# A change to a kernel

A Trainium2 kernel in Tile for eight cores. Each change is traced through the code before it is run; then its result is given, and at the end why.

## The inputs

From the reference program:

~~~python
D_MODEL = 1024
BATCH = 1
SEQ = 512
DEPTH = 1
PLE_DIM = 256
SSD_WIDTH = D_MODEL // 2
ATT_WIDTH = D_MODEL - SSD_WIDTH
MIX_WIDTH = SSD_WIDTH + ATT_WIDTH
SSD_HEAD_DIM = 64
SSD_HEADS = SSD_WIDTH // SSD_HEAD_DIM
SSD_GROUPS = 2
SSD_STATE = 128
SSD_CONV = 4
SSD_CHUNK = 128
SSD_CONV_CH = SSD_WIDTH + 2 * SSD_GROUPS * SSD_STATE
SSD_NORM_EPS = 1e-5
ATT_HEAD_DIM = 64
ATT_HEADS = ATT_WIDTH // (2 * ATT_HEAD_DIM)
Q_BLOCK = 128
SUBLN_EPS = 1e-5
OFF_Z = 0
OFF_XBC = OFF_Z + SSD_WIDTH
OFF_DT = OFF_XBC + SSD_CONV_CH
OFF_Q = OFF_DT + SSD_HEADS
OFF_K = OFF_Q + ATT_WIDTH
OFF_V = OFF_K + ATT_WIDTH
IN_PROJ = OFF_V + ATT_WIDTH
N_EXPERTS = 32
TOP_K = 4
D_EXPERT = D_MODEL
SWIGLU_LIMIT = 7.0
SWIGLU_ALPHA = 1.702
EXPERT_BLOCK = 128
NORM_EPS = 1e-6
kernel_name = 'hybrid_ssd_diffattn_moe_ple'
~~~

The reference program's inputs, by name, type and shape, before any split over the cores:

~~~text
x: bfloat16 [1, 512, 1024]
p: bfloat16 [1, 1, 512, 256]
g_mix: bfloat16 [1, 1024]
w_in: bfloat16 [1, 1024, 3080]
conv_w: bfloat16 [1, 4, 1024]
conv_b: bfloat16 [1, 1024]
dt_bias: bfloat16 [1, 8]
a_log: bfloat16 [1, 8]
d_skip: bfloat16 [1, 8]
ssd_norm_w: bfloat16 [1, 512]
lam_q1: bfloat16 [1, 64]
lam_k1: bfloat16 [1, 64]
lam_q2: bfloat16 [1, 64]
lam_k2: bfloat16 [1, 64]
subln_w: bfloat16 [1, 128]
w_out: bfloat16 [1, 1024, 1024]
g_ffn: bfloat16 [1, 1024]
w_router: bfloat16 [1, 1024, 32]
b_router: bfloat16 [1, 32]
w_up: bfloat16 [1, 32, 1024, 2048]
b_up: bfloat16 [1, 32, 2048]
w_down: bfloat16 [1, 32, 1024, 1024]
b_down: bfloat16 [1, 32, 1024]
g_ple: bfloat16 [1, 1024]
w_ple_gate: bfloat16 [1, 1024, 1024]
w_ple_proj: bfloat16 [1, 256, 1024]
g_final: bfloat16 [1024]
~~~

## The kernel

This version passes the check below.

~~~python
import numpy as np
import ml_dtypes
import concourse.bass as bass
from concourse import mybir
ALL = ("core_a", "core_b", "hbm")
F32 = mybir.dt.float32
BF = mybir.dt.bfloat16
ACT = mybir.ActivationFunctionType
OP = mybir.AluOpType
AX = mybir.AxisListType
GROUPS = [list(range(8))]
NEG = -1.0e30
def input_shard_spec():
    return {
        "p": (None, None, ALL, None),
        "w_up": (None, ALL, None, None),
        "b_up": (None, ALL, None),
        "w_down": (None, ALL, None, None),
        "dt_bias": (None, ALL),
        "a_log": (None, ALL),
        "d_skip": (None, ALL),
    }
def _consts():
    i = np.arange(128)
    ident = np.eye(128)
    tri = (i[:, None] <= i[None, :]).astype(np.float64)
    tris = (i[:, None] < i[None, :]).astype(np.float64)
    ones = np.ones((128, 128))
    neg = np.where(i[:, None] <= i[None, :], 0.0, NEG)
    iota1 = np.broadcast_to(i[None, :] + 1.0, (128, 128))
    pair = (i[:, None] % 64 == i[None, :] % 64).astype(np.float64)
    p = i % 64
    r, ii = p // 32, p % 32
    xx = np.arange(160)
    maskw = np.where(xx[None, :] <= (64 * r + ii + 32)[:, None], 0.0, NEG)
    id2 = (i[:, None] % 64 == np.arange(64)[None, :]).astype(np.float64)
    parts = dict(ident=ident, tri=tri, tris=tris, ones=ones, neg=neg, iota1=iota1, pair=pair, maskw=maskw, id2=id2)
    off, o = {}, 0
    for k, v in parts.items():
        off[k] = (o, o + v.shape[1])
        o += v.shape[1]
    return np.concatenate(list(parts.values()), axis=1).astype(ml_dtypes.bfloat16), off
def kernel(tc, ins, outs):
    nc = tc.nc
    out = outs[0]
    V, S, G, T, SY = nc.vector, nc.scalar, nc.gpsimd, nc.tensor, nc.sync
    ds = bass.ds
    ctab, coff = _consts()
    cdram = nc.inline_tensor(ctab, name="ctab")
    cpool = tc.sbuf_pool(name="cpool", bufs=1)
    C = cpool.__enter__()
    wpool = tc.sbuf_pool(name="wpool", bufs=1)
    W = wpool.__enter__()
    psp = tc.psum_pool(name="psp", bufs=1)
    PP = psp.__enter__()
    def ps(dt=F32):
        return PP.tile([128, 512 if dt == F32 else 1024], dt, name="ps", tag="ps", bufs=8)
    spid = SY.partition_id()
    ct = C.tile([128, ctab.shape[1]], BF, name="ct")
    def cc_(k):
        a, b = coff[k]
        return ct[:, a:b]
    ident = cc_("ident")
    smix = tc.sbuf_pool(name="smix", bufs=1)
    M = smix.__enter__()
    sp1 = tc.sbuf_pool(name="sp1", bufs=1)
    P1 = sp1.__enter__()
    x = ins["x"][0]
    x_sb = P1.tile([128, 4, 1024], BF, name="x_sb")
    for a in range(4):
        SY.dma_start(out=x_sb[:, a, :], in_=x[a * 128:(a + 1) * 128, :])
    S.dma_start(out=ct[:], in_=cdram[:, :])
    rows = C.tile([24, 128], BF, name="rows")
    V.memset(rows[:], 0.0)
    S.dma_start(out=rows[0:8, :], in_=ins["g_mix"][0].rearrange("(k p) -> k p", p=128))
    w_in = ins["w_in"][0].rearrange("(k p) n -> p k n", p=128)
    w_sb = P1.tile([128, 8, 769], BF, name="w_sb")
    segs = [
        (128, 256, 1024 + (spid // 4) * 128),
        (256, 384, 1280 + (spid // 4) * 128),
        (0, 64, 512 + spid * 64),
        (64, 128, spid * 64),
        (768, 769, 1536 + spid),
        (640, 768, 2568 + (spid // 2) * 128),
        (512, 640, 2056 + (spid // 2) * 128),
        (384, 512, 1544 + (spid // 2) * 128),
    ]
    with nc.allow_non_contiguous_dma(reason="column slices"):
        for lo, hi, off in segs:
            SY.dma_start(out=w_sb[:, :, lo:hi], in_=w_in[:, :, ds(off, hi - lo)])
    cw, cb = ins["conv_w"][0], ins["conv_b"][:, :]
    SY.dma_start(out=rows[8:12, :], in_=cw[:, ds(512 + (spid // 4) * 128, 128)])
    SY.dma_start(out=rows[12:13, :], in_=cb[:, ds(512 + (spid // 4) * 128, 128)])
    SY.dma_start(out=rows[13:17, :], in_=cw[:, ds(768 + (spid // 4) * 128, 128)])
    SY.dma_start(out=rows[17:18, :], in_=cb[:, ds(768 + (spid // 4) * 128, 128)])
    SY.dma_start(out=rows[18:22, 0:64], in_=cw[:, ds(spid * 64, 64)])
    SY.dma_start(out=rows[22:23, 0:64], in_=cb[:, ds(spid * 64, 64)])
    hv = C.tile([128, 3], BF, name="hv")
    for j, nm in enumerate(("dt_bias", "a_log", "d_skip")):
        S.dma_start(out=hv[:, j:j + 1], in_=ins[nm][0:1, :].partition_broadcast(128) if False else ins[nm][:, :].broadcast_to([128, 1]))
    lamr = C.tile([128, 4, 64], BF, name="lamr")
    for j, nm in enumerate(("lam_q1", "lam_k1", "lam_q2", "lam_k2")):
        S.dma_start(out=lamr[:, j, :], in_=ins[nm][:, :].broadcast_to([128, 64]))
    wu_t, wd_t = [None] * 4, [None] * 4
    def load_wu(e):
        wu_t[e] = W.tile([128, 8, 2048], BF, name="wu", tag="wu", bufs=3)
        src = ins["w_up"][0][e].rearrange("(k p) n -> p k n", p=128)
        for k in range(0, 8, 2):
            SY.dma_start(out=wu_t[e][:, k:k + 2, :], in_=src[:, k:k + 2, :])
    def load_wd(e):
        wd_t[e] = W.tile([128, 8, 1024], BF, name="wd", tag="wd", bufs=2)
        src = ins["w_down"][0][e].rearrange("(k p) n -> p k n", p=128)
        for k in range(0, 8, 4):
            SY.dma_start(out=wd_t[e][:, k:k + 4, :], in_=src[:, k:k + 4, :])
    load_wu(0)
    load_wd(0)
    load_wu(1)
    rows2 = C.tile([40, 256], BF, name="rows2")
    V.memset(rows2[:], 0.0)
    S.dma_start(out=rows2[0:32, :], in_=ins["b_up"][0].rearrange("e (m x) -> (e m) x", x=256))
    rows3 = C.tile([32, 128], BF, name="rows3")
    V.memset(rows3[:], 0.0)
    S.dma_start(out=rows3[0:8, :], in_=ins["g_ple"][0].rearrange("(k p) -> k p", p=128))
    S.dma_start(out=rows3[8:16, :], in_=ins["g_ffn"][0].rearrange("(k p) -> k p", p=128))
    S.dma_start(out=rows3[16:17, :], in_=ins["subln_w"][:, :])
    S.dma_start(out=rows3[17:25, 0:64], in_=ins["ssd_norm_w"][0].rearrange("(k p) -> k p", p=64))
    gf_b = C.tile([128, 512], BF, name="gf_b")
    x_own = C.tile([128, 512], BF, name="x_own")
    gfin2 = ins["g_final"].rearrange("(o d) -> o d", o=1)
    for h in range(2):
        hs = slice(64 * h, 64 * h + 64)
        fs = slice(512 * h, 512 * h + 512)
        S.dma_start(out=gf_b[hs, :], in_=ins["g_ffn"][:, fs].broadcast_to([64, 512]))
        SY.dma_start(out=x_own[hs, :], in_=x[ds(spid * 64, 64), fs])
    wr = C.tile([128, 8, 32], BF, name="wr")
    S.dma_start(out=wr[:], in_=ins["w_router"][0].rearrange("(k p) n -> p k n", p=128))
    br_b = C.tile([64, 32], BF, name="br_b")
    S.dma_start(out=br_b[:], in_=ins["b_router"][:, :].broadcast_to([64, 32]))
    nhalf = C.tile([128, 8], F32, name="nhalf")
    V.memset(nhalf[:], -0.5)
    trif = C.tile([128, 128], F32, name="trif")
    G.tensor_copy(trif[:], cc_("tri"))
    pairf = C.tile([128, 128], F32, name="pairf")
    G.tensor_copy(pairf[:], cc_("pair"))
    def rstd(dst, src, n, eps, parts, cols):
        tmp = M2.tile([128, 8], F32, name="rstd_tmp", tag="rstd_tmp", bufs=2)
        V.tensor_scalar(tmp[0:parts, 0:cols], src, 1.0 / n, eps, OP.mult, OP.add)
        G.tensor_tensor(out=dst, in0=tmp[0:parts, 0:cols], in1=nhalf[0:parts, 0:cols], op=OP.pow)
    M2 = C
    rT = C.tile([128, 24], F32, name="rT")
    pt = ps(BF)
    T.transpose(pt[:, 0:24], rows[:], ident[0:24, 0:24])
    V.tensor_copy(rT[:], pt[:, 0:24])
    cwh = C.tile([128, 15], F32, name="cwh")
    V.tensor_scalar_mul(cwh[:], rT[:, 8:23], 0.5)
    r3T = C.tile([128, 32], F32, name="r3T")
    pt = ps(BF)
    T.transpose(pt[:, 0:32], rows3[:], ident[0:32, 0:32])
    V.tensor_copy(r3T[:], pt[:, 0:32])
    bupT = C.tile([128, 2, 32], F32, name="bupT")
    pt = ps(BF)
    r2v = rows2[:].rearrange("r (p i) -> r i p", i=2)
    for i in range(2):
        T.transpose(pt[:, i * 32:i * 32 + 32], r2v[0:32, i, :], ident[0:32, 0:32])
    V.tensor_copy(bupT[:].rearrange("p i c -> p (i c)"), pt[:, 0:64])
    ss = C.tile([128, 4], F32, name="ss")
    rr = C.tile([128, 4], F32, name="rr")
    xT = P1.tile([128, 8, 512], BF, name="xT")
    tps = [ps(BF) for _ in range(4)]
    for a in range(4):
        junk = M.tile([128, 1024], BF, name="junk", tag="junk", bufs=1)
        if a % 2 == 0:
            S.activation(junk[:], x_sb[:, a, :], ACT.Square, accum_out=ss[:, a:a + 1])
        else:
            V.scalar_tensor_tensor(out=junk[:], in0=x_sb[:, a, :], scalar=1.0, in1=x_sb[:, a, :], op0=OP.mult, op1=OP.mult, accum_out=ss[:, a:a + 1])
        rstd(rr[:, a:a + 1], ss[:, a:a + 1], 1024, 1e-6, 128, 1)
        V.tensor_scalar_mul(x_sb[:, a, :], x_sb[:, a, :], rr[:, a:a + 1])
        for k in range(8):
            o = (k % 2) * 512 + a * 128
            T.transpose(tps[k // 2][:, o:o + 128], x_sb[:, a, k * 128:(k + 1) * 128], ident)
    for k in range(8):
        src = tps[k // 2][:, (k % 2) * 512:(k % 2) * 512 + 512]
        if k % 2 == 0:
            V.tensor_scalar_mul(xT[:, k, :], src, rT[:, k:k + 1])
        else:
            S.activation(xT[:, k, :], src, ACT.Copy, scale=rT[:, k:k + 1])
    def proj(lo, hi):
        p_ = ps()
        for k in range(8):
            T.matmul(p_[0:hi - lo, :], w_sb[:, k, lo:hi], xT[:, k, :], start=(k == 0), stop=(k == 7))
        return p_
    def conv(p_, parts, c0, nm):
        acc = M.tile([128, 512], F32, name="acc_" + nm, tag="cacc", bufs=2)
        th = M.tile([128, 512], F32, name="th_" + nm, tag="cth", bufs=2)
        o = M.tile([parts, 512], BF, name="cv_" + nm)
        S.activation(acc[0:parts, :], p_[0:parts, :], ACT.Identity, scale=cwh[0:parts, c0 + 3:c0 + 4], bias=cwh[0:parts, c0 + 4:c0 + 5])
        for s in (1, 2, 3):
            V.scalar_tensor_tensor(out=acc[0:parts, s:512], in0=p_[0:parts, 0:512 - s], scalar=cwh[0:parts, c0 + 3 - s:c0 + 4 - s], in1=acc[0:parts, s:512], op0=OP.mult, op1=OP.add)
        S.activation(th[0:parts, :], acc[0:parts, :], ACT.Tanh)
        V.scalar_tensor_tensor(out=o[:], in0=th[0:parts, :], scalar=1.0, in1=acc[0:parts, :], op0=OP.add, op1=OP.mult)
        return o
    vps = [ps(), ps()]
    for a in range(4):
        o_ = vps[a // 2][:, (a % 2) * 129:(a % 2) * 129 + 129]
        for k in range(8):
            T.matmul(o_, xT[:, k, a * 128:(a + 1) * 128], w_sb[:, k, 640:769], start=(k == 0), stop=(k == 7))
    v_sb = M.tile([128, 4, 128], BF, name="v_sb")
    dtr = M.tile([128, 4], F32, name="dtr")
    for i in range(2):
        pv = vps[i][:, 0:258].rearrange("p (a n) -> p a n", n=129)
        V.tensor_scalar(dtr[:, 2 * i:2 * i + 2], pv[:, :, 128], hv[:, 0:1], None, OP.add)
        S.copy(v_sb[:, 2 * i:2 * i + 2, :], pv[:, :, 0:128])
    nabs = M.tile([128, 4], F32, name="nabs")
    V.scalar_tensor_tensor(out=nabs[:], in0=dtr[:], scalar=-1.0, in1=dtr[:], op0=OP.mult, op1=OP.min)
    e1 = M.tile([128, 4], F32, name="e1")
    S.activation(e1[:], nabs[:], ACT.Exp)
    al = M.tile([128, 1], F32, name="al")
    S.activation(al[:], hv[:, 1:2], ACT.Exp)
    l1 = M.tile([128, 4], F32, name="l1")
    S.activation(l1[:], e1[:], ACT.Ln, bias=1.0)
    dt = M.tile([128, 4], F32, name="dt")
    V.scalar_tensor_tensor(out=dt[:], in0=dtr[:], scalar=0.0, in1=l1[:], op0=OP.max, op1=OP.add)
    adt = M.tile([128, 4], F32, name="adt")
    V.tensor_scalar(adt[:], dt[:], al[:], -1.0, OP.mult, OP.mult)
    pB = proj(128, 256)
    pC = proj(256, 384)
    pX = proj(0, 128)
    BT = conv(pB, 128, 0, "B")
    CT = conv(pC, 128, 5, "C")
    XTc = conv(pX, 64, 10, "X")
    thz_ = M.tile([128, 512], F32, name="thz", tag="cth", bufs=2)
    thz = thz_[0:64, :]
    S.activation(thz, pX[64:128, :], ACT.Tanh, scale=0.5)
    zc_ = M.tile([128, 512], F32, name="zc", tag="cacc", bufs=2)
    zc = zc_[0:64, :]
    S.copy(zc, pX[64:128, :])
    sz2 = M.tile([64, 512], F32, name="sz2")
    G.tensor_scalar(sz2[:], thz, 1.0, None, OP.add)
    G.tensor_tensor(out=sz2[:], in0=sz2[:], in1=zc, op=OP.mult)
    pa = ps()
    T.matmul(pa[:, 0:4], trif[:], adt[:], start=True, stop=True)
    nacum = M.tile([128, 4], F32, name="nacum")
    V.tensor_scalar_mul(nacum[:], pa[:, 0:4], -1.0)
    adtB = M.tile([128, 4, 128], F32, name="adtB")
    V.tensor_copy(adtB[:], adt[:].unsqueeze(2).to_broadcast([128, 4, 128]))
    pAb = ps()
    for c in range(4):
        T.matmul(pAb[:, c * 128:(c + 1) * 128], adtB[:, c, :], trif[:], start=(c == 0), stop=True, skip_group_check=True)
    eA = M.tile([128, 512], BF, name="eA")
    S.activation(eA[:], pAb[:], ACT.Exp)
    dec = M.tile([128, 4], F32, name="dec")
    alast = M.tile([128, 4], F32, name="alast")
    V.tensor_copy(alast[:], pAb[:].rearrange("p (c l) -> p c l", l=128)[:, :, 127])
    V.tensor_add(dec[:], alast[:], nacum[:])
    S.activation(dec[:], dec[:], ACT.Exp)
    dl = M.tile([128, 4], F32, name="dl")
    S.activation(dl[:], alast[:], ACT.Exp)
    for c in range(4):
        T.matmul(pAb[:, c * 128:(c + 1) * 128], ident, cc_("neg"), start=False, stop=True, skip_group_check=True)
    LT = M.tile([128, 512], BF, name="LT")
    for c in range(4):
        S.activation(LT[:, c * 128:(c + 1) * 128], pAb[:, c * 128:(c + 1) * 128], ACT.Exp, bias=nacum[:, c:c + 1])
    pCB = ps()
    for c in range(4):
        cs = slice(c * 128, (c + 1) * 128)
        T.matmul(pCB[:, cs], BT[:, cs], CT[:, cs], start=True, stop=True)
    MT = M.tile([128, 512], BF, name="MT")
    V.tensor_tensor(out=MT[:], in0=pCB[:], in1=LT[:], op=OP.mult)
    CP = M.tile([128, 512], BF, name="CP")
    V.tensor_tensor(out=CP[:], in0=CT[:], in1=eA[:], op=OP.mult)
    pXT = ps(BF)
    for c in range(4):
        T.transpose(pXT[:, c * 64:(c + 1) * 64], XTc[:, c * 128:(c + 1) * 128], ident[0:64, 0:64])
    Xd = M.tile([128, 4, 64], BF, name="Xd")
    V.tensor_tensor(out=Xd[:], in0=pXT[:, 0:256].rearrange("p (c n) -> p c n", n=64), in1=dt[:].unsqueeze(2).to_broadcast([128, 4, 64]), op=OP.mult)
    Xe = M.tile([128, 4, 64], BF, name="Xe")
    V.tensor_tensor(out=Xe[:], in0=Xd[:], in1=dec[:].unsqueeze(2).to_broadcast([128, 4, 64]), op=OP.mult)
    pBT = ps(BF)
    for c in range(3):
        T.transpose(pBT[:, c * 128:(c + 1) * 128], BT[:, c * 128:(c + 1) * 128], ident)
    Bk = M.tile([128, 384], BF, name="Bk")
    S.copy(Bk[:], pBT[:, 0:384])
    pS = ps()
    for c in range(3):
        T.matmul(pS[:, c * 64:(c + 1) * 64], Bk[:, c * 128:(c + 1) * 128], Xe[:, c, :], start=True, stop=True)
    Hs = M.tile([128, 3, 64], F32, name="Hs")
    Hb = M.tile([128, 3, 64], BF, name="Hb")
    V.tensor_copy(Hs[:, 0, :], pS[:, 0:64])
    for c in (1, 2):
        V.scalar_tensor_tensor(out=Hs[:, c, :], in0=Hs[:, c - 1, :], scalar=dl[:, c:c + 1], in1=pS[:, c * 64:(c + 1) * 64], op0=OP.mult, op1=OP.add)
    V.tensor_copy(Hb[:], Hs[:])
    Dd = M.tile([64, 64], BF, name="Dd")
    V.tensor_scalar(Dd[:], ident[0:64, 0:64], hv[0:64, 2:3], None, OP.mult)
    pY = ps()
    T.matmul(pY[0:64, :], Dd[:], XTc[:], start=True, stop=False, skip_group_check=True)
    for c in range(4):
        cs = slice(c * 128, (c + 1) * 128)
        T.matmul(pY[0:64, cs], Xd[:, c, :], MT[:, cs], start=False, stop=(c == 0), skip_group_check=True)
        if c:
            T.matmul(pY[0:64, cs], Hb[:, c - 1, :], CP[:, cs], start=False, stop=True, skip_group_check=True)
    ysrc = M.tile([64, 512], BF, name="ysrc")
    V.scalar_tensor_tensor(out=ysrc[:], in0=pY[0:64, :], scalar=0.5, in1=sz2[:], op0=OP.mult, op1=OP.mult)
    qd = T.partition_id()
    dvid = V.partition_id()
    msk = M.tile([128, 128], BF, name="msk")
    mw = cc_("maskw")
    V.tensor_copy(msk[:], mw[:, ds(32 - (dvid % 2) * 32, 128)])
    lam2 = M.tile([128, 2, 64], F32, name="lam2")
    V.tensor_tensor(out=lam2[:], in0=lamr[:, 0:4:2, :], in1=lamr[:, 1:4:2, :], op=OP.mult)
    lams = M.tile([128, 2], F32, name="lams")
    V.reduce_sum(lams[:], lam2[:], axis=AX.X)
    S.activation(lams[:], lams[:], ACT.Exp)
    coef = M.tile([128, 1], F32, name="coef")
    V.memset(coef[:], 1.0)
    V.scalar_tensor_tensor(out=coef[64:128, :], in0=lams[64:128, 1:2], scalar=-0.2, in1=lams[64:128, 0:1], op0=OP.add, op1=OP.subtract)
    pK = proj(512, 640)
    kT = M.tile([128, 512], BF, name="kT")
    V.tensor_copy(kT[:], pK[:])
    pQ = ps()
    qoff = (qd % 2) * 32
    for k in range(8):
        xr = xT[:, k, :].rearrange("p (r t) -> p r t", t=64)
        T.matmul(pQ[:, 0:256], w_sb[:, k, 384:512], xr[:, :, ds(qoff, 32)], start=(k == 0), stop=(k == 7))
    qbd = M.tile([128, 4, 2, 64], BF, name="qbd")
    G.memset(qbd[:], 0.0)
    for j in range(2):
        js = slice(64 * j, 64 * j + 64)
        V.tensor_copy(qbd[js, :, j, :], pQ[js, 0:256].rearrange("p (b q) -> p b q", q=64))
    sp1.__exit__(None, None, None)
    sp2 = tc.sbuf_pool(name="sp2", bufs=1, reuse_waits="tile")
    P2 = sp2.__enter__()
    sden = M.tile([128, 4], F32, name="sden")
    nmax = M.tile([128, 4], F32, name="nmax")
    A_t = []
    for b in range(4):
        ext = (b + 1) * 128
        pS_ = ps()
        T.matmul(pS_[:, 0:ext], qbd[:, b, :, :].rearrange("p j q -> p (j q)"), kT[:, 0:ext], start=True, stop=False, skip_group_check=True)
        T.matmul(pS_[:, b * 128:ext], ident, msk[:], start=False, stop=True, skip_group_check=True)
        V.reduce_max(nmax[:, b:b + 1], pS_[:, 0:ext], axis=AX.X)
        V.tensor_scalar_mul(nmax[:, b:b + 1], nmax[:, b:b + 1], -0.125)
        A_b = M.tile([128, ext], BF, name=f"A{b}")
        S.activation(A_b[:, 0:ext], pS_[:, 0:ext], ACT.Exp, scale=0.125, bias=nmax[:, b:b + 1], accum_out=sden[:, b:b + 1])
        A_t.append(A_b)
    rden = M.tile([128, 4], F32, name="rden")
    V.reciprocal(rden[:], sden[:])
    V.tensor_scalar(rden[:], rden[:], coef[:], None, OP.mult)
    pW = [ps(), ps()]
    WT = M.tile([128, 10, 64], BF, name="WT")
    idx = 0
    for b in range(4):
        Db = M.tile([128, 64], BF, name="Db", tag="Db", bufs=4)
        V.tensor_scalar(Db[:], cc_("id2"), rden[:, b:b + 1], None, OP.mult)
        for kt in range(b + 1):
            o_ = pW[0][:, idx * 64:idx * 64 + 64] if idx < 6 else pW[1][:, (idx - 6) * 64:(idx - 6) * 64 + 64]
            T.matmul(o_, A_t[b][:, kt * 128:(kt + 1) * 128], Db[:], start=True, stop=True)
            idx += 1
    V.tensor_copy(WT[:, 0:6, :].rearrange("p a q -> p (a q)"), pW[0][:, 0:384])
    S.copy(WT[:, 6:10, :].rearrange("p a q -> p (a q)"), pW[1][:, 0:256])
    pO = ps()
    idx = 0
    for b in range(4):
        o_ = pO[(b % 2) * 64:(b % 2) * 64 + 64, (b // 2) * 128:(b // 2) * 128 + 128]
        for kt in range(b + 1):
            T.matmul(o_, WT[:, idx, :], v_sb[:, kt, :], start=(kt == 0), stop=(kt == b))
            idx += 1
    oss = M.tile([128, 2], F32, name="oss")
    orr = M.tile([128, 2], F32, name="orr")
    o_sb = M.tile([128, 256], BF, name="o_sb")
    V.tensor_copy(o_sb[:], pO[:, 0:256])
    for i in range(2):
        jk = M.tile([128, 128], BF, name="jk", tag="jk", bufs=2)
        S.activation(jk[:], pO[:, i * 128:(i + 1) * 128], ACT.Square, accum_out=oss[:, i:i + 1])
    rstd(orr[:], oss[:], 128, 1e-5, 128, 2)
    pOT = ps()
    for i in range(2):
        D2 = M.tile([128, 128], BF, name="D2", tag="D2", bufs=2)
        V.tensor_scalar(D2[:], ident, orr[:, i:i + 1], None, OP.mult)
        T.matmul(pOT[:, i * 128:(i + 1) * 128], o_sb[:, i * 128:(i + 1) * 128], D2[:], start=True, stop=True)
    osrc = M.tile([128, 256], BF, name="osrc")
    S.copy(osrc[:], pOT[:, 0:256])
    def exchange(dst, src, n=1, **kw):
        with tc.collective(replica_groups=GROUPS, shared_outs=[dst], sems=1) as cc:
            (recv,) = cc.sems
            inc = cc.remote_dma_broadcast_einops(dst, src, remote_sem=recv, **kw)
            cc.wait_inc(recv, inc, acquire=[dst])
    y_r = C.tile([64, 8, 64], BF, name="y_r")
    o_r = C.tile([128, 8, 32], BF, name="o_r")
    exchange(y_r[:], ysrc[:].rearrange("p (s t) -> p s t", t=64), rearrange="R p S t -> S p R t")
    exchange(o_r[:], osrc[:].rearrange("p (s t) -> p s t", t=32), rearrange="R p S t -> S p R t")
    wos = P2.tile([64, 8, 1024], BF, name="wos")
    woa = P2.tile([128, 4, 1024], BF, name="woa")
    wo = ins["w_out"][0]
    SY.dma_start(out=wos[:], in_=wo[0:512, :].rearrange("(h p) n -> p h n", p=64))
    SY.dma_start(out=woa[:], in_=wo[512:1024, :].rearrange("(h p) n -> p h n", p=128))
    for h in range(8):
        G.tensor_scalar(wos[:, h, :], wos[:, h, :], r3T[0:64, 17 + h:18 + h], 1.0, OP.mult, OP.mult)
    for h in range(4):
        G.tensor_scalar(woa[:, h, :], woa[:, h, :], r3T[:, 16:17], 0.8, OP.mult, OP.mult)
    wrg = C.tile([128, 8, 32], BF, name="wrg")
    for k in range(8):
        G.tensor_scalar(wrg[:, k, :], wr[:, k, :], r3T[:, 8 + k:9 + k], 1.0, OP.mult, OP.mult)
    load_wd(1)
    load_wu(2)
    sq = P2.tile([64, 8, 64], BF, name="sq")
    S.activation(sq[:], y_r[:], ACT.Square)
    pst = ps()
    for g in range(2):
        for h in range(2):
            for j in range(4):
                T.matmul(pst[64 * h:64 * h + 64, g:g + 1], sq[:, 4 * g + j, :], cc_("ones")[0:64, 0:1], start=(j == 0), stop=(j == 3))
    rg = C.tile([128, 2], F32, name="rg")
    rstd(rg[:], pst[:, 0:2], 256, 1e-5, 128, 2)
    pG = [ps(), ps(), ps()]
    for g in range(2):
        for j in range(4):
            for h in range(2):
                T.matmul(pG[g][64 * h:64 * h + 64, :], y_r[:, 4 * g + j, :], wos[:, 4 * g + j, h * 512:(h + 1) * 512], start=(j == 0), stop=(j == 3))
    for j in range(4):
        for h in range(2):
            T.matmul(pG[2][64 * h:64 * h + 64, :], o_r[:, 2 * j:2 * j + 2, :].rearrange("p a t -> p (a t)"), woa[:, j, h * 512:(h + 1) * 512], start=(j == 0), stop=(j == 3))
    x1 = C.tile([128, 512], F32, name="x1")
    V.tensor_tensor(out=x1[:], in0=pG[2][:], in1=x_own[:], op=OP.add)
    for g in range(2):
        V.scalar_tensor_tensor(out=x1[:], in0=pG[g][:], scalar=rg[:, g:g + 1], in1=x1[:], op0=OP.mult, op1=OP.add)
    sp2.__exit__(None, None, None)
    smix.__exit__(None, None, None)
    spe = tc.sbuf_pool(name="spe", bufs=1, reuse_waits="tile")
    E = spe.__enter__()
    M2 = C
    def row_rstd(src, nm):
        jk = E.tile([128, 512], BF, name="jkr", tag="jkr", bufs=1)
        s1 = E.tile([128, 1], F32, name="s1", tag="s1", bufs=2)
        S.activation(jk[:], src, ACT.Square, accum_out=s1[:])
        p_ = ps()
        T.matmul(p_[:, 0:1], pairf[:], s1[:], start=True, stop=True)
        r_ = E.tile([128, 1], F32, name="r_" + nm)
        rstd(r_[:], p_[:, 0:1], 1024, 1e-6, 128, 1)
        return r_
    def transpose_own(src, nm):
        xb = E.tile([128, 512], BF, name="xb_" + nm, tag="xbo", bufs=1)
        S.copy(xb[:], src)
        p_ = ps(BF)
        for kk in range(4):
            T.transpose(p_[:, kk * 128:(kk + 1) * 128], xb[:, kk * 128:(kk + 1) * 128], ident)
        o = E.tile([128, 4, 2, 64], BF, name="xt_" + nm, tag="xto", bufs=1)
        V.tensor_copy(o[:].rearrange("p a b c -> p (a b c)"), p_[:, 0:512])
        return o
    x1T = transpose_own(x1[:], "1")
    r1 = row_rstd(x1[:], "1")
    t_own = E.tile([128, 512], BF, name="t_own")
    V.scalar_tensor_tensor(out=t_own[:], in0=x1[:], scalar=r1[:], in1=gf_b[:], op0=OP.mult, op1=OP.mult)
    t_all = E.tile([128, 8, 512], BF, name="t_all", tag="big8", bufs=2)
    exchange(t_all[:], t_own[:], repeat="R (h p) f -> S (R p) h f", sizes=dict(h=8))
    pl = ps()
    for k in range(8):
        h, kk = k // 4, k % 4
        T.matmul(pl[0:64, 0:32], x1T[:, kk, h, :], wrg[:, k, :], start=(k == 0), stop=(k == 7))
    lg = E.tile([64, 32], F32, name="lg")
    V.scalar_tensor_tensor(out=lg[:], in0=pl[0:64, 0:32], scalar=r1[0:64, :], in1=br_b[:], op0=OP.mult, op1=OP.add)
    m8 = E.tile([64, 8], F32, name="m8")
    V.max(m8[:], lg[:])
    nm0 = E.tile([64, 1], F32, name="nm0")
    V.tensor_scalar_mul(nm0[:], m8[:, 0:1], -1.0)
    V.memset(m8[:, 4:8], -3.0e38)
    lr = E.tile([64, 32], F32, name="lr")
    V.match_replace(out=lr[:], in_to_replace=m8[:], in_values=lg[:], imm_value=-3.0e38)
    ex = E.tile([64, 32], F32, name="ex")
    S.activation(ex[:], lg[:], ACT.Exp, bias=nm0[:])
    mk = E.tile([64, 32], F32, name="mk")
    V.tensor_tensor(out=mk[:], in0=lr[:], in1=lg[:], op=OP.not_equal)
    gs = E.tile([64, 1], F32, name="gs")
    V.scalar_tensor_tensor(out=ex[:], in0=ex[:], scalar=1.0, in1=mk[:], op0=OP.mult, op1=OP.mult, accum_out=gs[:])
    V.reciprocal(gs[:], gs[:])
    gate = E.tile([64, 32], F32, name="gate")
    V.tensor_scalar(gate[:], ex[:], gs[:], None, OP.mult)
    g_t = E.tile([128, 4, 4], F32, name="g_t")
    exchange(g_t[:], gate[:].rearrange("t (s e) -> t s e", e=4), rearrange="R (a p) S e -> S (R p) a e", sizes=dict(a=4))
    mask = E.tile([128, 4, 4], BF, name="mask")
    V.tensor_scalar(mask[:], g_t[:], 0.0, None, OP.is_gt)
    pp_ = ps()
    mf = mask[:].rearrange("p a e -> p (a e)")
    T.matmul(pp_[:, 0:16], cc_("tris"), mf, start=True, stop=False, skip_group_check=True)
    for s in (1, 2, 3):
        T.matmul(pp_[:, 4 * s:16], cc_("ones"), mf[:, 0:16 - 4 * s], start=False, stop=(s == 3), skip_group_check=True)
    pos = E.tile([128, 4, 4], BF, name="pos")
    V.scalar_tensor_tensor(out=pos[:].rearrange("p a e -> p (a e)"), in0=pp_[:, 0:16], scalar=1.0, in1=mf, op0=OP.add, op1=OP.mult)
    gh = E.tile([128, 4, 4], BF, name="gh")
    V.tensor_scalar(gh[:], g_t[:], 0.5, None, OP.mult)
    Pm, GT = [], []
    for e in range(4):
        Pe = E.tile([128, 4, 128], BF, name=f"P{e}")
        V.tensor_tensor(out=Pe[:], in0=cc_("iota1").unsqueeze(1).to_broadcast([128, 4, 128]), in1=pos[:, :, e:e + 1].to_broadcast([128, 4, 128]), op=OP.is_equal)
        Pm.append(Pe)
    y_all = E.tile([128, 4, 1024], BF, name="y_all")
    for e in range(4):
        if e == 1:
            load_wd(2)
            load_wu(3)
        if e == 2:
            load_wd(3)
        px = [ps(), ps()]
        for kd in range(8):
            h, kk = kd // 4, kd % 4
            for a in range(4):
                T.matmul(px[h][:, kk * 128:(kk + 1) * 128], t_all[:, h * 4 + a, kk * 128:(kk + 1) * 128], Pm[e][:, a, :], start=(a == 0), stop=(a == 3))
        xs = E.tile([128, 8, 128], BF, name="xs", tag="xs", bufs=2)
        S.copy(xs[:, 0:4, :].rearrange("p a q -> p (a q)"), px[0][:])
        V.tensor_copy(xs[:, 4:8, :].rearrange("p a q -> p (a q)"), px[1][:])
        Ge = E.tile([128, 4, 128], BF, name="Ge", tag="Ge", bufs=2)
        G.tensor_tensor(out=Ge[:], in0=Pm[e][:], in1=gh[:, :, e:e + 1].to_broadcast([128, 4, 128]), op=OP.mult)
        pgt = ps(BF)
        for a in range(4):
            T.transpose(pgt[:, a * 128:(a + 1) * 128], Ge[:, a, :], ident)
        GTe = E.tile([128, 512], BF, name=f"GT{e}")
        S.copy(GTe[:], pgt[:, 0:512])
        GT.append(GTe)
        act = E.tile([128, 8, 128], BF, name="act", tag="act", bufs=2)
        for hf in range(2):
            pgu = [ps(), ps()]
            for mm in range(4):
                m = hf * 4 + mm
                for i in range(2):
                    for k in range(8):
                        T.matmul(pgu[i][:, mm * 128:(mm + 1) * 128], wu_t[e][:, k, m * 256 + i:(m + 1) * 256:2], xs[:, k, :], start=(k == 0), stop=(k == 7))
            gu = []
            for i in range(2):
                t_ = E.tile([128, 4, 128], BF, name=f"gu{i}", tag=f"gu{i}", bufs=2)
                c0 = e * 8 + hf * 4
                V.tensor_tensor(out=t_[:], in0=pgu[i][:].rearrange("p (m q) -> p m q", q=128), in1=bupT[:, i, c0:c0 + 4].unsqueeze(2).to_broadcast([128, 4, 128]), op=OP.add)
                gu.append(t_)
            V.tensor_scalar(gu[0][:], gu[0][:], 7.0, None, OP.min)
            V.tensor_scalar(gu[1][:], gu[1][:], 7.0, -7.0, OP.min, OP.max)
            th = E.tile([128, 4, 128], BF, name="thm", tag="thm", bufs=2)
            S.activation(th[:], gu[0][:], ACT.Tanh, scale=0.851)
            V.scalar_tensor_tensor(out=gu[0][:], in0=th[:], scalar=1.0, in1=gu[0][:], op0=OP.add, op1=OP.mult)
            V.scalar_tensor_tensor(out=act[:, hf * 4:hf * 4 + 4, :], in0=gu[1][:], scalar=1.0, in1=gu[0][:], op0=OP.add, op1=OP.mult)
        py = [ps(), ps()]
        for f in range(8):
            for h in range(2):
                T.matmul(py[h][:], act[:, f, :], wd_t[e][:, f, h * 512:(h + 1) * 512], start=(f == 0), stop=(f == 7))
        S.copy(y_all[:, e, 0:512], py[0][:])
        V.tensor_copy(y_all[:, e, 512:1024], py[1][:])
    wgp = W.tile([128, 11, 1024], BF, name="wgp", tag="wu", bufs=3)
    wg = wgp[:, 0:8, :]
    wp = wgp[:, 8:10, :]
    bd_sb = wgp[0:32, 10, :]
    SY.dma_start(out=wg, in_=ins["w_ple_gate"][0].rearrange("(k p) n -> p k n", p=128))
    SY.dma_start(out=wp, in_=ins["w_ple_proj"][0].rearrange("(k p) n -> p k n", p=128))
    SY.dma_start(out=bd_sb, in_=ins["b_down"][0])
    gfin_b = E.tile([128, 512], BF, name="gfin_b")
    for h in range(2):
        SY.dma_start(out=gfin_b[64 * h:64 * h + 64, :], in_=gfin2[:, 512 * h:512 * h + 512].broadcast_to([64, 512]))
    p_sb = E.tile([64, 256], BF, name="p_sb")
    SY.dma_start(out=p_sb[:], in_=ins["p"][0, 0])
    for k in range(8):
        G.tensor_scalar(wg[:, k, :], wg[:, k, :], r3T[:, k:k + 1], 1.0, OP.mult, OP.mult)
    ppT = ps(BF)
    for k in range(2):
        T.transpose(ppT[:, k * 64:(k + 1) * 64], p_sb[:, k * 128:(k + 1) * 128], ident[0:64, 0:64])
    pTs = E.tile([128, 128], BF, name="pTs")
    S.copy(pTs[:], ppT[:, 0:128])
    ppp = ps()
    for k in range(2):
        for h in range(2):
            T.matmul(ppp[64 * h:64 * h + 64, :], pTs[:, k * 64:(k + 1) * 64], wp[:, k, h * 512:(h + 1) * 512], start=(k == 0), stop=(k == 1))
    pph = E.tile([128, 512], F32, name="pph")
    S.mul(pph[:], ppp[:], 0.5)
    gb = E.tile([64, 32], BF, name="gb")
    V.tensor_copy(gb[:], gate[:])
    pgb = ps(BF)
    T.transpose(pgb[0:32, 0:64], gb[:], ident[0:64, 0:64])
    gTb = E.tile([32, 64], BF, name="gTb")
    V.tensor_copy(gTb[:], pgb[0:32, 0:64])
    pbd = ps()
    for h in range(2):
        T.matmul(pbd[64 * h:64 * h + 64, :], gTb[:], bd_sb[:, h * 512:(h + 1) * 512], start=True, stop=True)
    x1b = E.tile([128, 512], F32, name="x1b")
    V.tensor_tensor(out=x1b[:], in0=pbd[:], in1=x1[:], op=OP.add)
    acc = E.tile([128, 8, 512], BF, name="acc", tag="big8", bufs=2)
    rc = E.tile([128, 8, 512], BF, name="rc", tag="big8", bufs=2)
    for h in range(2):
        for a in range(4):
            pc = ps()
            for e in range(4):
                T.matmul(pc[:], GT[e][:, a * 128:(a + 1) * 128], y_all[:, e, h * 512:(h + 1) * 512], start=(e == 0), stop=(e == 3))
            if a % 2 == 0:
                S.copy(acc[:, h * 4 + a, :], pc[:])
            else:
                V.tensor_copy(acc[:, h * 4 + a, :], pc[:])
    exchange(rc[:], acc[:], rearrange="R (S p) h f -> S (h p) R f")
    pm = ps()
    for r in range(8):
        T.matmul(pm[:], ident, rc[:, r, :], start=(r == 0), stop=(r == 7))
    x2 = E.tile([128, 512], F32, name="x2")
    V.tensor_tensor(out=x2[:], in0=pm[:], in1=x1b[:], op=OP.add)
    x2T = transpose_own(x2[:], "2")
    r2 = row_rstd(x2[:], "2")
    V.tensor_scalar_mul(r2[:], r2[:], 0.5)
    pgt2 = ps()
    for k in range(8):
        h0, kk = k // 4, k % 4
        for h in range(2):
            T.matmul(pgt2[64 * h:64 * h + 64, :], x2T[:, kk, h0, :], wg[:, k, h * 512:(h + 1) * 512], start=(k == 0), stop=(k == 7))
    sg = E.tile([128, 512], F32, name="sg")
    S.activation(sg[:], pgt2[:], ACT.Tanh, scale=r2[:])
    V.scalar_tensor_tensor(out=sg[:], in0=sg[:], scalar=1.0, in1=pph[:], op0=OP.add, op1=OP.mult)
    V.tensor_add(x2[:], x2[:], sg[:])
    r4 = row_rstd(x2[:], "3")
    o_own = E.tile([128, 512], BF, name="o_own")
    V.scalar_tensor_tensor(out=o_own[:], in0=x2[:], scalar=r4[:], in1=gfin_b[:], op0=OP.mult, op1=OP.mult)
    o_all = E.tile([128, 8, 512], BF, name="o_all", tag="big8", bufs=2)
    exchange(o_all[:], o_own[:], repeat="R p f -> S p R f")
    ov = out[0].rearrange("(r t) n -> t r n", t=64)
    for h in range(2):
        SY.dma_start(out=ov[:, :, h * 512:(h + 1) * 512], in_=o_all[64 * h:64 * h + 64, :, :])
    spe.__exit__(None, None, None)
    psp.__exit__(None, None, None)
    wpool.__exit__(None, None, None)
    cpool.__exit__(None, None, None)
~~~

## The check

Each version is built for the chip and then run in the instruction-level simulator with its race detector on. The run must end, and the outputs must be finite and agree with the reference within bounds. A version can fail by a data race, a semaphore race, a deadlock, NaN or inf, wrong values, a read of memory that it has not written, or a refusal by the build. The simulator fills memory that was never written with NaN and refuses most reads of bytes that still belong to an earlier tile. Tile gives a tile its slot at its first write; tiles of one tag take their slots in the order in which the code first writes them, while other ready work may be reordered; a deadlock over slots is found when the kernel is built. The race detector takes semaphore waits and drains, with what follows from them, as order. Queue order serves between TensorE's matmuls and transposes, except in the row-tile case below; on another engine it does not order a compute instruction's write after an earlier compute instruction's read, whatever the distance. It also counts as data races, when nothing orders them, two engines on one PSUM bank and 32-partition quadrant, reads included; two matmuls from different row tiles of one tiling mode into one bank and quadrant; and two Pool instructions in which different Q7 cores both read or both write the same 16 partitions, the cores being counted from each operand's start partition. A wait on an engine's compute instruction covers its earlier compute instructions. Most reads of SBUF or PSUM bytes last written under another tensor's name are refused, padding included.

## Change 1, to the kernel above

~~~diff
--- before.py
+++ after.py
@@ -5,6 +5,7 @@
 ALL = ("core_a", "core_b", "hbm")
 F32 = mybir.dt.float32
 BF = mybir.dt.bfloat16
+HF = mybir.dt.float16
 ACT = mybir.ActivationFunctionType
 OP = mybir.AluOpType
 AX = mybir.AxisListType
@@ -61,6 +62,7 @@
         a, b = coff[k]
         return ct[:, a:b]
     ident = cc_("ident")
+    identh = C.tile([128, 128], HF, name="identh")
     smix = tc.sbuf_pool(name="smix", bufs=1)
     M = smix.__enter__()
     sp1 = tc.sbuf_pool(name="sp1", bufs=1)
@@ -70,6 +72,7 @@
     for a in range(4):
         SY.dma_start(out=x_sb[:, a, :], in_=x[a * 128:(a + 1) * 128, :])
     S.dma_start(out=ct[:], in_=cdram[:, :])
+    V.tensor_copy(identh[:], ident)
     rows = C.tile([24, 128], BF, name="rows")
     V.memset(rows[:], 0.0)
     S.dma_start(out=rows[0:8, :], in_=ins["g_mix"][0].rearrange("(k p) -> k p", p=128))
@@ -108,7 +111,7 @@
         for k in range(0, 8, 2):
             SY.dma_start(out=wu_t[e][:, k:k + 2, :], in_=src[:, k:k + 2, :])
     def load_wd(e):
-        wd_t[e] = W.tile([128, 8, 1024], BF, name="wd", tag="wd", bufs=2)
+        wd_t[e] = W.tile([128, 8, 1024], BF, name="wd", tag="wd", bufs=1)
         src = ins["w_down"][0][e].rearrange("(k p) n -> p k n", p=128)
         for k in range(0, 8, 4):
             SY.dma_start(out=wd_t[e][:, k:k + 4, :], in_=src[:, k:k + 4, :])
@@ -165,8 +168,9 @@
     V.tensor_copy(bupT[:].rearrange("p i c -> p (i c)"), pt[:, 0:64])
     ss = C.tile([128, 4], F32, name="ss")
     rr = C.tile([128, 4], F32, name="rr")
-    xT = P1.tile([128, 8, 512], BF, name="xT")
-    tps = [ps(BF) for _ in range(4)]
+    xT = P1.tile([128, 8, 512], HF, name="xT")
+    xn = P1.tile([128, 4, 1024], HF, name="xn")
+    tps = [ps(HF) for _ in range(4)]
     for a in range(4):
         junk = M.tile([128, 1024], BF, name="junk", tag="junk", bufs=1)
         if a % 2 == 0:
@@ -174,10 +178,10 @@
         else:
             V.scalar_tensor_tensor(out=junk[:], in0=x_sb[:, a, :], scalar=1.0, in1=x_sb[:, a, :], op0=OP.mult, op1=OP.mult, accum_out=ss[:, a:a + 1])
         rstd(rr[:, a:a + 1], ss[:, a:a + 1], 1024, 1e-6, 128, 1)
-        V.tensor_scalar_mul(x_sb[:, a, :], x_sb[:, a, :], rr[:, a:a + 1])
+        V.tensor_scalar_mul(xn[:, a, :], x_sb[:, a, :], rr[:, a:a + 1])
         for k in range(8):
             o = (k % 2) * 512 + a * 128
-            T.transpose(tps[k // 2][:, o:o + 128], x_sb[:, a, k * 128:(k + 1) * 128], ident)
+            T.transpose(tps[k // 2][:, o:o + 128], xn[:, a, k * 128:(k + 1) * 128], identh[:])
     for k in range(8):
         src = tps[k // 2][:, (k % 2) * 512:(k % 2) * 512 + 512]
         if k % 2 == 0:
@@ -192,7 +196,7 @@
     def conv(p_, parts, c0, nm):
         acc = M.tile([128, 512], F32, name="acc_" + nm, tag="cacc", bufs=2)
         th = M.tile([128, 512], F32, name="th_" + nm, tag="cth", bufs=2)
-        o = M.tile([parts, 512], BF, name="cv_" + nm)
+        o = M.tile([parts, 512], HF, name="cv_" + nm)
         S.activation(acc[0:parts, :], p_[0:parts, :], ACT.Identity, scale=cwh[0:parts, c0 + 3:c0 + 4], bias=cwh[0:parts, c0 + 4:c0 + 5])
         for s in (1, 2, 3):
             V.scalar_tensor_tensor(out=acc[0:parts, s:512], in0=p_[0:parts, 0:512 - s], scalar=cwh[0:parts, c0 + 3 - s:c0 + 4 - s], in1=acc[0:parts, s:512], op0=OP.mult, op1=OP.add)
@@ -204,7 +208,7 @@
         o_ = vps[a // 2][:, (a % 2) * 129:(a % 2) * 129 + 129]
         for k in range(8):
             T.matmul(o_, xT[:, k, a * 128:(a + 1) * 128], w_sb[:, k, 640:769], start=(k == 0), stop=(k == 7))
-    v_sb = M.tile([128, 4, 128], BF, name="v_sb")
+    v_sb = M.tile([128, 4, 128], HF, name="v_sb")
     dtr = M.tile([128, 4], F32, name="dtr")
     for i in range(2):
         pv = vps[i][:, 0:258].rearrange("p (a n) -> p a n", n=129)
@@ -246,7 +250,7 @@
     pAb = ps()
     for c in range(4):
         T.matmul(pAb[:, c * 128:(c + 1) * 128], adtB[:, c, :], trif[:], start=(c == 0), stop=True, skip_group_check=True)
-    eA = M.tile([128, 512], BF, name="eA")
+    eA = M.tile([128, 512], HF, name="eA")
     S.activation(eA[:], pAb[:], ACT.Exp)
     dec = M.tile([128, 4], F32, name="dec")
     alast = M.tile([128, 4], F32, name="alast")
@@ -257,39 +261,39 @@
     S.activation(dl[:], alast[:], ACT.Exp)
     for c in range(4):
         T.matmul(pAb[:, c * 128:(c + 1) * 128], ident, cc_("neg"), start=False, stop=True, skip_group_check=True)
-    LT = M.tile([128, 512], BF, name="LT")
+    LT = M.tile([128, 512], HF, name="LT")
     for c in range(4):
         S.activation(LT[:, c * 128:(c + 1) * 128], pAb[:, c * 128:(c + 1) * 128], ACT.Exp, bias=nacum[:, c:c + 1])
     pCB = ps()
     for c in range(4):
         cs = slice(c * 128, (c + 1) * 128)
         T.matmul(pCB[:, cs], BT[:, cs], CT[:, cs], start=True, stop=True)
-    MT = M.tile([128, 512], BF, name="MT")
+    MT = M.tile([128, 512], HF, name="MT")
     V.tensor_tensor(out=MT[:], in0=pCB[:], in1=LT[:], op=OP.mult)
-    CP = M.tile([128, 512], BF, name="CP")
+    CP = M.tile([128, 512], HF, name="CP")
     V.tensor_tensor(out=CP[:], in0=CT[:], in1=eA[:], op=OP.mult)
-    pXT = ps(BF)
+    pXT = ps(HF)
     for c in range(4):
-        T.transpose(pXT[:, c * 64:(c + 1) * 64], XTc[:, c * 128:(c + 1) * 128], ident[0:64, 0:64])
-    Xd = M.tile([128, 4, 64], BF, name="Xd")
+        T.transpose(pXT[:, c * 64:(c + 1) * 64], XTc[:, c * 128:(c + 1) * 128], identh[0:64, 0:64])
+    Xd = M.tile([128, 4, 64], HF, name="Xd")
     V.tensor_tensor(out=Xd[:], in0=pXT[:, 0:256].rearrange("p (c n) -> p c n", n=64), in1=dt[:].unsqueeze(2).to_broadcast([128, 4, 64]), op=OP.mult)
-    Xe = M.tile([128, 4, 64], BF, name="Xe")
+    Xe = M.tile([128, 4, 64], HF, name="Xe")
     V.tensor_tensor(out=Xe[:], in0=Xd[:], in1=dec[:].unsqueeze(2).to_broadcast([128, 4, 64]), op=OP.mult)
-    pBT = ps(BF)
+    pBT = ps(HF)
     for c in range(3):
-        T.transpose(pBT[:, c * 128:(c + 1) * 128], BT[:, c * 128:(c + 1) * 128], ident)
-    Bk = M.tile([128, 384], BF, name="Bk")
+        T.transpose(pBT[:, c * 128:(c + 1) * 128], BT[:, c * 128:(c + 1) * 128], identh[:])
+    Bk = M.tile([128, 384], HF, name="Bk")
     S.copy(Bk[:], pBT[:, 0:384])
     pS = ps()
     for c in range(3):
         T.matmul(pS[:, c * 64:(c + 1) * 64], Bk[:, c * 128:(c + 1) * 128], Xe[:, c, :], start=True, stop=True)
     Hs = M.tile([128, 3, 64], F32, name="Hs")
-    Hb = M.tile([128, 3, 64], BF, name="Hb")
+    Hb = M.tile([128, 3, 64], HF, name="Hb")
     V.tensor_copy(Hs[:, 0, :], pS[:, 0:64])
     for c in (1, 2):
         V.scalar_tensor_tensor(out=Hs[:, c, :], in0=Hs[:, c - 1, :], scalar=dl[:, c:c + 1], in1=pS[:, c * 64:(c + 1) * 64], op0=OP.mult, op1=OP.add)
     V.tensor_copy(Hb[:], Hs[:])
-    Dd = M.tile([64, 64], BF, name="Dd")
+    Dd = M.tile([64, 64], HF, name="Dd")
     V.tensor_scalar(Dd[:], ident[0:64, 0:64], hv[0:64, 2:3], None, OP.mult)
     pY = ps()
     T.matmul(pY[0:64, :], Dd[:], XTc[:], start=True, stop=False, skip_group_check=True)
@@ -298,7 +302,7 @@
         T.matmul(pY[0:64, cs], Xd[:, c, :], MT[:, cs], start=False, stop=(c == 0), skip_group_check=True)
         if c:
             T.matmul(pY[0:64, cs], Hb[:, c - 1, :], CP[:, cs], start=False, stop=True, skip_group_check=True)
-    ysrc = M.tile([64, 512], BF, name="ysrc")
+    ysrc = M.tile([64, 512], HF, name="ysrc")
     V.scalar_tensor_tensor(out=ysrc[:], in0=pY[0:64, :], scalar=0.5, in1=sz2[:], op0=OP.mult, op1=OP.mult)
     qd = T.partition_id()
     dvid = V.partition_id()
@@ -314,14 +318,14 @@
     V.memset(coef[:], 1.0)
     V.scalar_tensor_tensor(out=coef[64:128, :], in0=lams[64:128, 1:2], scalar=-0.2, in1=lams[64:128, 0:1], op0=OP.add, op1=OP.subtract)
     pK = proj(512, 640)
-    kT = M.tile([128, 512], BF, name="kT")
+    kT = M.tile([128, 512], HF, name="kT")
     V.tensor_copy(kT[:], pK[:])
     pQ = ps()
     qoff = (qd % 2) * 32
     for k in range(8):
         xr = xT[:, k, :].rearrange("p (r t) -> p r t", t=64)
         T.matmul(pQ[:, 0:256], w_sb[:, k, 384:512], xr[:, :, ds(qoff, 32)], start=(k == 0), stop=(k == 7))
-    qbd = M.tile([128, 4, 2, 64], BF, name="qbd")
+    qbd = M.tile([128, 4, 2, 64], HF, name="qbd")
     G.memset(qbd[:], 0.0)
     for j in range(2):
         js = slice(64 * j, 64 * j + 64)
@@ -339,17 +343,17 @@
         T.matmul(pS_[:, b * 128:ext], ident, msk[:], start=False, stop=True, skip_group_check=True)
         V.reduce_max(nmax[:, b:b + 1], pS_[:, 0:ext], axis=AX.X)
         V.tensor_scalar_mul(nmax[:, b:b + 1], nmax[:, b:b + 1], -0.125)
-        A_b = M.tile([128, ext], BF, name=f"A{b}")
+        A_b = M.tile([128, ext], HF, name=f"A{b}")
         S.activation(A_b[:, 0:ext], pS_[:, 0:ext], ACT.Exp, scale=0.125, bias=nmax[:, b:b + 1], accum_out=sden[:, b:b + 1])
         A_t.append(A_b)
     rden = M.tile([128, 4], F32, name="rden")
     V.reciprocal(rden[:], sden[:])
     V.tensor_scalar(rden[:], rden[:], coef[:], None, OP.mult)
     pW = [ps(), ps()]
-    WT = M.tile([128, 10, 64], BF, name="WT")
+    WT = M.tile([128, 10, 64], HF, name="WT")
     idx = 0
     for b in range(4):
-        Db = M.tile([128, 64], BF, name="Db", tag="Db", bufs=4)
+        Db = M.tile([128, 64], HF, name="Db", tag="Db", bufs=4)
         V.tensor_scalar(Db[:], cc_("id2"), rden[:, b:b + 1], None, OP.mult)
         for kt in range(b + 1):
             o_ = pW[0][:, idx * 64:idx * 64 + 64] if idx < 6 else pW[1][:, (idx - 6) * 64:(idx - 6) * 64 + 64]
@@ -366,7 +370,7 @@
             idx += 1
     oss = M.tile([128, 2], F32, name="oss")
     orr = M.tile([128, 2], F32, name="orr")
-    o_sb = M.tile([128, 256], BF, name="o_sb")
+    o_sb = M.tile([128, 256], HF, name="o_sb")
     V.tensor_copy(o_sb[:], pO[:, 0:256])
     for i in range(2):
         jk = M.tile([128, 128], BF, name="jk", tag="jk", bufs=2)
@@ -374,18 +378,18 @@
     rstd(orr[:], oss[:], 128, 1e-5, 128, 2)
     pOT = ps()
     for i in range(2):
-        D2 = M.tile([128, 128], BF, name="D2", tag="D2", bufs=2)
+        D2 = M.tile([128, 128], HF, name="D2", tag="D2", bufs=2)
         V.tensor_scalar(D2[:], ident, orr[:, i:i + 1], None, OP.mult)
         T.matmul(pOT[:, i * 128:(i + 1) * 128], o_sb[:, i * 128:(i + 1) * 128], D2[:], start=True, stop=True)
-    osrc = M.tile([128, 256], BF, name="osrc")
+    osrc = M.tile([128, 256], HF, name="osrc")
     S.copy(osrc[:], pOT[:, 0:256])
     def exchange(dst, src, n=1, **kw):
         with tc.collective(replica_groups=GROUPS, shared_outs=[dst], sems=1) as cc:
             (recv,) = cc.sems
             inc = cc.remote_dma_broadcast_einops(dst, src, remote_sem=recv, **kw)
             cc.wait_inc(recv, inc, acquire=[dst])
-    y_r = C.tile([64, 8, 64], BF, name="y_r")
-    o_r = C.tile([128, 8, 32], BF, name="o_r")
+    y_r = C.tile([64, 8, 64], HF, name="y_r")
+    o_r = C.tile([128, 8, 32], HF, name="o_r")
     exchange(y_r[:], ysrc[:].rearrange("p (s t) -> p s t", t=64), rearrange="R p S t -> S p R t")
     exchange(o_r[:], osrc[:].rearrange("p (s t) -> p s t", t=32), rearrange="R p S t -> S p R t")
     wos = P2.tile([64, 8, 1024], BF, name="wos")
@@ -393,11 +397,12 @@
     wo = ins["w_out"][0]
     SY.dma_start(out=wos[:], in_=wo[0:512, :].rearrange("(h p) n -> p h n", p=64))
     SY.dma_start(out=woa[:], in_=wo[512:1024, :].rearrange("(h p) n -> p h n", p=128))
+    wosh, woah = wos[:].bitcast(HF), woa[:].bitcast(HF)
     for h in range(8):
-        G.tensor_scalar(wos[:, h, :], wos[:, h, :], r3T[0:64, 17 + h:18 + h], 1.0, OP.mult, OP.mult)
+        G.tensor_scalar(wosh[:, h, :], wos[:, h, :], r3T[0:64, 17 + h:18 + h], 1.0, OP.mult, OP.mult)
     for h in range(4):
-        G.tensor_scalar(woa[:, h, :], woa[:, h, :], r3T[:, 16:17], 0.8, OP.mult, OP.mult)
-    wrg = C.tile([128, 8, 32], BF, name="wrg")
+        G.tensor_scalar(woah[:, h, :], woa[:, h, :], r3T[:, 16:17], 0.8, OP.mult, OP.mult)
+    wrg = C.tile([128, 8, 32], HF, name="wrg")
     for k in range(8):
         G.tensor_scalar(wrg[:, k, :], wr[:, k, :], r3T[:, 8 + k:9 + k], 1.0, OP.mult, OP.mult)
     load_wd(1)
@@ -415,10 +420,10 @@
     for g in range(2):
         for j in range(4):
             for h in range(2):
-                T.matmul(pG[g][64 * h:64 * h + 64, :], y_r[:, 4 * g + j, :], wos[:, 4 * g + j, h * 512:(h + 1) * 512], start=(j == 0), stop=(j == 3))
+                T.matmul(pG[g][64 * h:64 * h + 64, :], y_r[:, 4 * g + j, :], wosh[:, 4 * g + j, h * 512:(h + 1) * 512], start=(j == 0), stop=(j == 3))
     for j in range(4):
         for h in range(2):
-            T.matmul(pG[2][64 * h:64 * h + 64, :], o_r[:, 2 * j:2 * j + 2, :].rearrange("p a t -> p (a t)"), woa[:, j, h * 512:(h + 1) * 512], start=(j == 0), stop=(j == 3))
+            T.matmul(pG[2][64 * h:64 * h + 64, :], o_r[:, 2 * j:2 * j + 2, :].rearrange("p a t -> p (a t)"), woah[:, j, h * 512:(h + 1) * 512], start=(j == 0), stop=(j == 3))
     x1 = C.tile([128, 512], F32, name="x1")
     V.tensor_tensor(out=x1[:], in0=pG[2][:], in1=x_own[:], op=OP.add)
     for g in range(2):
@@ -438,12 +443,12 @@
         rstd(r_[:], p_[:, 0:1], 1024, 1e-6, 128, 1)
         return r_
     def transpose_own(src, nm):
-        xb = E.tile([128, 512], BF, name="xb_" + nm, tag="xbo", bufs=1)
+        xb = E.tile([128, 512], HF, name="xb_" + nm, tag="xbo", bufs=1)
         S.copy(xb[:], src)
-        p_ = ps(BF)
+        p_ = ps(HF)
         for kk in range(4):
-            T.transpose(p_[:, kk * 128:(kk + 1) * 128], xb[:, kk * 128:(kk + 1) * 128], ident)
-        o = E.tile([128, 4, 2, 64], BF, name="xt_" + nm, tag="xto", bufs=1)
+            T.transpose(p_[:, kk * 128:(kk + 1) * 128], xb[:, kk * 128:(kk + 1) * 128], identh[:])
+        o = E.tile([128, 4, 2, 64], HF, name="xt_" + nm, tag="xto", bufs=1)
         V.tensor_copy(o[:].rearrange("p a b c -> p (a b c)"), p_[:, 0:512])
         return o
     x1T = transpose_own(x1[:], "1")
~~~

### Trace

1. Hunks in order.
 - `HF` is defined; `identh` [128,128] fp16 is added in `C`, filled by `V.tensor_copy(identh[:], ident)` after the `ct` DMA.
 - Tag `wd` goes from `bufs=2` to `bufs=1`.
 - `xT` becomes fp16; new `xn` [128,4,1024] fp16 in `P1`; `tps` uses `ps(HF)`; the transposes read `xn` with `identh`.
 - SSD tiles become fp16: `cv_*`, `v_sb`, `eA`, `LT`, `MT`, `CP`, `Xd`, `Xe`, `Bk`, `Hb`, `Dd`, `ysrc`, with `pXT` and `pBT`.
 - Attention tiles become fp16: `kT`, `qbd`, `A_b`, `WT`, `Db`, `o_sb`, `D2`, `osrc`.
 - `y_r`, `o_r` become fp16; `wosh`, `woah` are bitcast views written in place; `wrg` becomes fp16.
 - `transpose_own` works in fp16.

2. `identh`: does a write precede each read? `V.tensor_copy(identh[:], ident)` stands after `S.dma_start(out=ct[:], ...)`, which writes all of `ct`; Tile tracks that read-after-write. The first reader is the transpose of `xn`, much later. It covers all 128×128 elements, and 0 and 1 are exact in fp16. The slices `identh[0:64, 0:64]` match the 64 partitions of `XTc`.

3. PSUM shapes: `ps` gives `512 if dt == F32 else 1024`, so `ps(HF)` is 1024 × 2 = 2048 bytes, one bank, as for BF. For k=7, a=3, o = 512 + 384 = 896 and the write ends at 1024. The count of `ps` tiles is unchanged.

4. Transpose dtypes. The PSUM page of the Trainium skill states that a transpose writes its input dtype uncast. Pairs: `xn`→`tps` HF→HF; `XTc`→`pXT` HF→HF; `BT`→`pBT` HF→HF; `xb`→`p_` HF→HF. Left in bf16 and consistent: `rows`, `rows2`, `rows3`, `Ge`→`pgt`, `p_sb`→`ppT`, `gb`→`pgb`. Runs are contiguous and even (128, 64 in the fp16 transposes), so every pair is an aligned word. VectorE and ScalarE only read these; no fp16 engine write goes to PSUM.

5. Mixed matmuls: `proj` has bf16 `w_sb` against fp16 `xT`; `vps` has fp16 `xT` stationary with bf16 `w_sb`; `pQ` and `pgt2` mix too. Is a mix illegal? The skill does not say that the operands must share a 2-byte dtype, nor that they may differ; both are 2-byte operands on separate read ports. This stays a residual risk. The `pAb` and `pS_` mask matmuls keep both operands bf16 (`ident` with `neg` or `msk`), so -1e30 never enters fp16.

6. Overflow past 65504? `eA` is exp of a cumulative sum of `adt`, which is negative, so at most 1. `LT` is exp(A_l − A_s) with the mask at -1e30, so at most 1, and 0 when masked. `A_b` is exp of a value minus its maximum, at most 1. `Db` is at most about coef, since `sden` is at least 1. `D2` holds at most 1/sqrt(1e-5) ≈ 316. `xn` is normalised, at most 32 in magnitude for 1024 columns. `MT` and `Hb` are 128-term sums of convolution outputs, far below the limit for ordinary inputs. `xb` holds the residual. No infinity follows, and fp16 has three more mantissa bits than bf16 in this range.

7. `xn` replaces the in-place `x_sb`: `V.tensor_scalar_mul(xn[:, a, :], x_sb[:, a, :], rr...)` writes each row block a=0..3 fully before its eight transposes. `junk` reads of `x_sb` no longer meet a write to it.

8. Bitcast views: `wosh[:, h, :]` is written from `wos[:, h, :]`, the same bytes and element size, element i onto element i. Does an order break? Each Pool instruction touches its own column range h, and each Q7 core its own 16 partitions. All 8 and 4 blocks are converted before the `pG` matmuls that read `wosh` and `woah`. The tensor is still `wos`, so the bytes' name does not change. Whether the tracker follows a bitcast is not in the printed lines; it is a view of one tile.

9. Exchanges: `ysrc` and `y_r` are both fp16, `osrc` and `o_r` both fp16, so no cast. `sq` reads fp16 and writes bf16, matched with bf16 ones. `x1T` and `wrg` are both fp16.

10. Space: `wd` frees 8·1024·2 = 16384 bytes; `xn` adds 8192 in `P1` and `identh` 256 in `C`. All other changed tiles keep 2-byte elements. The peak falls.

11. `wd` with one slot: a cycle? `load_wd(0)` takes it. `load_wd(1)` is written before expert 0's `py` matmuls, the last readers of `wd_t[0]`, so its DMA waits for those. Do they need anything behind it? Expert 0 needs `wu_t[0]`, `wd_t[0]`, `t_all` and `Pm[0]`; none derives from wd 1. If SY kept code order, `load_wu(2)` would sit behind it, needed only by expert 2. The `wos` and `woa` loads stand before it.

12. Middle and last trips: at e=1 `load_wd(2)` is written before expert 1's `py`, and waits for it; expert 1 needs `wu_t[1]` and `wd_t[1]`, both issued earlier. `load_wu(3)` behind it waits for expert 0's `wu` slot and serves expert 3. At e=2 `load_wd(3)` waits for expert 2, which has `wu_t[2]` and `wd_t[2]`. The later SY loads (`wgp`, `gfin_b`, `p_sb`) serve code after the experts. First writes of tag `wd` go 0, 1, 2, 3 in code order, with each release depending only on earlier tiles.

13. One opening remains: the `t_all` and gate exchanges are written after `load_wd(1)`. Were they issued on SY strictly behind it, expert 0 would wait on them and they on expert 0. The issuing queue of `remote_dma_broadcast_einops` is not shown. Other ready work may be reordered past a tile with no slot, so the printed lines give no cycle.

14. Weighing: every new tile is written before it is read, dtypes pair up, ranges hold and space shrinks. The riskiest change is `bufs=1` on `wd`, which costs overlap; it is closed by expert e's `py` needing only `wd_t[e]`, already loaded. Lesser risks are mixed fp16/bf16 matmuls and the bitcast. The forecast is that it passes, with a slot deadlock as the likeliest failure.

Verdict before the run: it passes the check (chance of passing: 75 in 100).

### Result

The version passed the check.

## Why change 1 passed

A near version read memory that it had not written, or went out of bounds:

~~~text
concourse.bass_interp.WorkerFailure: Worker process crashed during simulation: 1 (exit code 1), 2 (exit code 1), 3 (exit code 1), 7 (exit code 1), 8 (exit code 1)
Worker 1 raised RuntimeError: Attempt to read data for sbuf tensor ct_105 (id: 6) accessed memory that's uninitialized
(The other workers' errors are in this exception's `raised`, and on stderr.)
~~~

From that version to this one:

~~~diff
--- before.py
+++ after.py
@@ -64,5 +64,4 @@
     ident = cc_("ident")
     identh = C.tile([128, 128], HF, name="identh")
-    V.tensor_copy(identh[:], ident)
     smix = tc.sbuf_pool(name="smix", bufs=1)
     M = smix.__enter__()
@@ -74,4 +73,5 @@
         SY.dma_start(out=x_sb[:, a, :], in_=x[a * 128:(a + 1) * 128, :])
     S.dma_start(out=ct[:], in_=cdram[:, :])
+    V.tensor_copy(identh[:], ident)
     rows = C.tile([24, 128], BF, name="rows")
     V.memset(rows[:], 0.0)
~~~

The easiest place to break was the new constant `identh`. It is filled by `V.tensor_copy(identh[:], ident)`, and `ident` is only a slice of `ct`, whose sole writer is `S.dma_start(out=ct[:], in_=cdram[:, :])`. Here the copy stands after that DMA, so Tile records a read after a write and makes VectorE wait for the load.

The near version has the same copy right after the `identh` tile is made, before the DMA is written. There the copy has no earlier writer to depend on, and the run stopped with "Attempt to read data for sbuf tensor ct_105 (id: 6) accessed memory that's uninitialized". Moving that one line is the whole difference between the two. The rule, that dependencies follow the order in which the code writes the accesses, comes from how Tile traces them; the message confirms its effect.

The other points hold too. The fp16 transposes write fp16 PSUM tiles, the mask matmuls with `cc_("neg")` and `msk` stay bf16, expert e's `py` matmuls need no `wd` tile but `wd_t[e]`, and the build found no cycle over the one `wd` slot. On a chip the early read would likely take stale bytes into `identh` (not run).

The trace in hindsight. The forecast was right. Step 2 decided it: it names the DMA that writes `ct` and the copy after it. Two slips change nothing in the forecast. Step 1 lists `v_sb` under the SSD tiles, though it holds the attention values that the `pO` matmuls read. Step 6 calls `Hb` a 128-term sum, though `Hs` carries each chunk's sum, scaled by `dl`, into the next, so its last block gathers 384 terms. The recounted numbers agree: 16384 bytes freed for `wd`, 8192 added for `xn`, 256 for `identh`, and a last transpose column range of 896 to 1024. The pass settles, for the build and simulator, step 5's mixed fp16 and bf16 matmuls, step 8's bitcast views and step 13's slot cycle. Steps 5, 8 and 13 rested on behaviour not printed, and said so. Step 14 ranked `bufs=1` as the riskiest change, while the near version broke at the `identh` copy.

To carry over. When a change adds a tile derived from a loaded constant table, check that the derivation is written after the load in code order, since a slice taken earlier is only a view and makes no dependency.
